# A change to a kernel

A Trainium2 kernel in raw Bass. Each change is traced through the code before it is run; then its result is given, and at the end why.

## The inputs

From the reference program:

~~~python
D_MODEL = 1024
BATCH = 1
SEQ = 512
DEPTH = 2
N_MIXERS = 2
N_A = (DEPTH + 1) // 2
N_B = DEPTH // 2
SSM_EXPAND = 2
D_INNER = SSM_EXPAND * D_MODEL
SSM_HEAD_DIM = 64
SSM_HEADS = D_INNER // SSM_HEAD_DIM
SSM_GROUPS = 8
SSM_HPG = SSM_HEADS // SSM_GROUPS
SSM_STATE = 128
CONV_K = 4
CONV_DIM = D_INNER + 2 * SSM_GROUPS * SSM_STATE
SSM_IN_DIM = D_INNER + CONV_DIM + SSM_HEADS
NORM_GROUP = D_INNER // SSM_GROUPS
CHUNK = 128
DT_MIN = 0.001
DT_MAX = 0.1
MLA_HEADS = 16
Q_LORA = 384
KV_LORA = 256
QK_NOPE = 64
QK_ROPE = 32
V_DIM = 64
QK_DIM = QK_NOPE + QK_ROPE
MLA_IN_DIM = Q_LORA + KV_LORA + QK_ROPE
ROPE_THETA = 10000.0
Q_BLOCK = 128
D_FF = 2816
EPS = 1e-6
DEPTH_2 = 1
HEAD_DIM = 64
BLOCK = 128
SWA_Q_HEADS = 8
SWA_KV_HEADS = 2
SWA_GROUP = SWA_Q_HEADS // SWA_KV_HEADS
WINDOW = 128
SWA_WIDTH = SWA_Q_HEADS * HEAD_DIM
KV_WIDTH = SWA_KV_HEADS * HEAD_DIM
LRU_WIDTH = D_MODEL // 4
LRU_BLOCKS = 8
LRU_BLOCK_W = LRU_WIDTH // LRU_BLOCKS
CONV_WIDTH = 4
LRU_C = 8.0
def setup_inputs(seed=0):
    out = dict(first_inputs(seed))
    for name, value in second_inputs(seed + 1).items():
        if name != "x":
            out[name + "_2"] = value
    return out
def setup_inputs(seed=0):
    import zlib
    import numpy as np
    out = dict(_drawn_inputs(seed))
    spreads = {}
    factors = {'mla_q_a_norm': 5.921,
     'mla_kv_a_norm': 3.462,
     'mla_q_norm': 5.507,
     'mla_k_norm': 5.454,
     'lru_ba_2': 64.0,
     'lru_bx_2': 50.66,
     'b_router_group_2': 18.292,
     'b_router_expert_2': 53.933,
     'norm_ffn_2': 2.84,
     'sinks_2': 3.836,
     'conv_b_2': 5.262}
    for name, (base, spread) in spreads.items():
        noise = np.random.default_rng([zlib.crc32(name.encode()), seed]).standard_normal(out[name].shape)
        drawn = base * np.exp(spread * noise) if base else spread * noise
        out[name] = jnp.asarray(drawn.astype(out[name].dtype))
    for name, factor in factors.items():
        out[name] = (out[name] * factor).astype(out[name].dtype)
    return out
~~~

## The kernel

This version passes the check below. Parts that the changes do not touch are left out, as marked.

~~~python
import concourse.bass as bass
import concourse.mybir as mybir
from concourse.alu_op_type import AluOpType as ALU
F32 = mybir.dt.float32
F32R = mybir.dt.float32r
I32 = mybir.dt.int32
ACT = mybir.ActivationFunctionType
AX = mybir.AxisListType.X
P = 128
T = 512
NT = T // P
D = 1024
# ... lines 13 to 18 left out
GROUPS, HG, HEAD_P, STATE = 8, 4, 64, 128
CONV_DIM = D_INNER + 2 * GROUPS * STATE
CONV_TILES = CONV_DIM // P
CONV_K = 4
SSM_HEADS = GROUPS * HG
MLA_HEADS, Q_LORA, KV_LORA, NOPE, ROPE, V_DIM = 16, 384, 256, 64, 32, 64
QK = NOPE + ROPE
HR = ROPE // 2
LQ, LK = Q_LORA // P, KV_LORA // P
# ... lines 28 to 38 left out
SLOTS = 4
UNIT = 8 * P
# ... lines 41 to 43 left out
def span(n):
    return slice(n * P, (n + 1) * P)
# ... lines 46 to 72 left out
        self.te, self.ve, self.ae, self.ge, self.se = nc.tensor, nc.vector, nc.scalar, nc.gpsimd, nc.sync
        self.base = (nc.sbuf_base + 63) // 64 * 64
# ... lines 75 to 82 left out
    def up(self, name, key, by=1):
        sem = self.sem(name)
        name, full = SHARED.get(name, name), name
        self.counts[name] += by
        self.seen[full, key] = self.counts[name]
        return sem, by
    def at(self, name, key):
        sem = self.sem(name)
        if self.values:
            return sem, self.values[name, key]
        return sem, 1
    def last(self, name):
        return self.sem(name), self.counts[SHARED.get(name, name)]
    def sb(self, name, shape, dt=F32):
        size = 4
        for n in shape[1:]:
            size *= n
        if size >= 1024:
            self.base = (self.base + 63) // 64 * 64
        self.n_names += 1
        t = self.nc.alloc_sbuf_tensor_at(f"{name}_{self.n_names}", list(shape), dt, offset=self.base)
        self.base += (size + 31) // 32 * 32
        assert self.base <= self.nc.sbuf_usable_end, (name, self.base)
        return t
    def sb_both(self, name, shape):
        at = self.base
        rounded = self.sb(name, shape, F32R)
        self.base = at
# ... lines 111 to 117 left out
    k.unit_at[stage] = len(k.units)
    k.units += units
def columns(w, c, width=P, at=0):
    return w[:, c:c + width], 0, P, at
def plan(k):
    d = k.d
    k.unit_at = {}
# ... lines 125 to 127 left out
        for half in range(2):
# ... lines 129 to 148 left out
    mla = [([columns(m_in, (LQ + LK) * P, ROPE), columns(m_in, 0, P - ROPE, ROPE)], KD, 1)]
# ... lines 150 to 167 left out
def load_unit(k, u):
    se = k.se
    if u >= SLOTS:
        se.wait_ge(*k.at("unit", u - SLOTS))
    for ap, start, stride, c in k.units[u][0]:
        n, width = ap.shape[0] // P, ap.shape[1]
# ... lines 174 to 176 left out
    ge = k.ge
# ... lines 178 to 181 left out
    ae = k.ae
# ... lines 183 to 189 left out
    te = k.te
    x_hi, x_lo = x
    hi, lo = k.w_hi[:, u % SLOTS, span(b)], k.w_lo[:, u % SLOTS, span(b)]
# ... lines 193 to 195 left out
def matmul_unit(k, u, banks, rhs, start=True, stop=True):
    te = k.te
    _, kt, mt = k.units[u]
# ... lines 199 to 204 left out
    te = k.te
# ... lines 206 to 220 left out
def gain(k, stage, m):
    return k.col("norm_w", NORM_AT[stage] * KD + m)
def norm_tensor(k, stage):
    te = k.te
# ... lines 225 to 233 left out
    ae = k.ae
# ... lines 235 to 241 left out
    ve = k.ve
# ... lines 243 to 254 left out
    ae = k.ae
# ... lines 256 to 265 left out
def residual_vector(k, tag, m, bank, gate, following=None, rows=None):
    ve = k.ve
# ... lines 268 to 276 left out
    ve = k.ve
# ... lines 278 to 285 left out
    ae = k.ae
# ... lines 287 to 292 left out
def tables(k):
# ... lines 294 to 320 left out
def setup_tiles(k):
    sb = k.sb
    k.bank = [k.nc.alloc_psum_tensor(f"bank{b}", [P, T], F32) for b in range(8)]
# ... lines 324 to 328 left out
    k.ring_at = k.base
# ... lines 330 to 332 left out
    k.nr = sb("norm_r", [P, T])
# ... lines 334 to 351 left out
    k.acs_rows = k.nc.dram_tensor("acs_rows", [SSM_HEADS, T], F32).ap()
# ... lines 353 to 356 left out
    k.table = sb("table", [P, 3, P])
    k.masks = sb("masks", [P, 5 * P])
    k.base = k.stage_at
def setup_pool(k):
    ge = k.ge
# ... lines 362 to 369 left out
    ge.affine_select(out=k.ident[:, :], in_=k.ident[:, :], compare_op=ALU.not_equal, fill=1.0, base=0, pattern=[[-1, P]],
                     channel_multiplier=1).then_inc(*k.up("const", "ident"))
    ge.affine_select(out=k.causal01[:, :], in_=k.causal01[:, :], compare_op=ALU.is_ge, fill=0.0, base=0, pattern=[[1, P]],
                     channel_multiplier=-1).then_inc(*k.up("const", "causal01"))
    for n, sign in ((1, -1), (3, 1)):
        ge.affine_select(out=masks[:, span(n)], in_=masks[:, span(n)], compare_op=ALU.is_ge, fill=NEG, base=0, pattern=[[-sign, P]],
                         channel_multiplier=sign).then_inc(*k.up("const", "masks"))
    split_pool(k, 0, 2)
def setup_sync(k):
    for tt in range(NT):
        k.se.dma_start(k.xn[:, tt, :], k.d["x"][0, span(tt), :]).then_inc(*k.up("load x", tt, 16))
def setup_scalar(k, placed):
    ae = k.ae
    ae.wait_ge(*k.at("const", "table"))
    for t, r, n, ap in placed:
        first = (t, r) == (0, 0)
# ... lines 386 to 398 left out
    ae = k.ae
# ... lines 400 to 402 left out
    ae = k.ae
# ... lines 404 to 408 left out
    te = k.te
# ... lines 410 to 418 left out
    te = k.te
    if m >= 4:
        te.wait_ge(*k.at("x", ("setup", m - 4)))
    for tt in range(NT):
        ins = te.transpose(k.bank[3 + m % 4][:, span(tt)], k.xn[:, tt, span(m)], k.ident[:, :])
    ins.then_inc(*k.up("turned", ("x", m)))
def column_tensor(k):
    te = k.te
# ... lines 427 to 429 left out
        ins = te.transpose(k.bank[6][:, span(t)], k.table[:, t, :], k.ident[:, :])
    ins.then_inc(*k.up("turned", "table"))
def setup_vector(k):
    ve = k.ve
# ... lines 434 to 459 left out
    ve = k.ve
    ve.tensor_copy(k.x[:, m, :], k.bank[3 + m % 4][:, :]).then_inc(*k.up("x", ("setup", m)))
def column_vector(k):
    ve = k.ve
# ... lines 464 to 469 left out
    k.base = k.mod_end_at if with_mod else k.stage_at
# ... lines 471 to 486 left out
    u0 = k.unit_at[stage]
    split_pool(k, u0 + 2, u0 + 2 * HALF_UNITS + 2)
def ffn_tensor(k, stage):
    te = k.te
    for half in range(2):
        u0, down = ffn_units(k, stage, half)
# ... lines 493 to 533 left out
    ae = k.ae
    for half in range(2):
        u0, down = ffn_units(k, stage, half)
# ... lines 537 to 559 left out
    ae = k.ae
# ... lines 561 to 565 left out
    ve = k.ve
    for half in range(2):
        u0, down = ffn_units(k, stage, half)
# ... lines 569 to 600 left out
    ve = k.ve
# ... lines 602 to 607 left out
    ve = k.ve
# ... lines 609 to 613 left out
    k.base = k.stage_at
# ... lines 615 to 621 left out
    ae = k.ae
    if (tiles, j) != ((0, 1), 0):
        before = (tiles, j - 1) if j else ((tiles[0] - 2, tiles[1] - 2), HALF_FF)
# ... lines 625 to 630 left out
    ve = k.ve
# ... lines 632 to 639 left out
    te = k.te
    te.wait_ge(*k.at("mod added", ((6, 7), HALF_FF)))
    for n in range(first, last):
        ins = te.matmul(k.bank[7 if n < MOD_EARLY else 0][:, n:n + SUM_COPIES], k.mod_acc[:, span(n)], k.ones[:, 0:SUM_COPIES], start=True, stop=True)
    ins.then_inc(*k.up("mod summed", last))
def mod_take_vector(k, first, last):
    ve = k.ve
# ... lines 647 to 649 left out
    ve = k.ve
# ... lines 651 to 658 left out
    te = k.te
# ... lines 660 to 663 left out
def projection_vector(k, tag, u0, gate, bank=lambda m: DOWN_BANKS[m % 2]):
# ... lines 665 to 673 left out
    ae = k.ae
# ... lines 675 to 677 left out
    ae.activation(e, e, ACT.Exp, scale=-1.0).then_inc(*k.up("softplus a", (key, 1)))
# ... lines 679 to 681 left out
    ve = k.ve
# ... lines 683 to 694 left out
    sb = k.sb
    k.base = k.stage_at
# ... lines 697 to 721 left out
def ssm_sync(k):
    se = k.se
# ... lines 724 to 740 left out
def ssm_sums_sync(k, g, c):
    se = k.se
    if g or c >= 2:
        before = (g, c - 2) if c >= 2 else (g - 1, c + 2)
# ... lines 745 to 747 left out
    sums = k.acs_rows[g * HG:(g + 1) * HG, span(c)]
    se.dma_start(k.acs_b[:, c % 2, :, :], sums.partition_broadcast(P)).then_inc(*k.up(f"acs load {c % 2}", (g, c), 16))
def ssm_pool(k):
    ge = k.ge
# ... lines 752 to 754 left out
    ge.affine_select(out=k.pick[:, :], in_=k.pick[:, :], compare_op=ALU.not_equal, fill=1.0, base=-(P - 1), pattern=[[0, P]],
                     channel_multiplier=1).then_inc(*k.up("pick", 1))
# ... lines 757 to 783 left out
    ge = k.ge
# ... lines 785 to 790 left out
    te = k.te
    u0 = k.unit_at["ssm"]
# ... lines 793 to 801 left out
        ins = te.transpose(k.bank[5][:, P + c * SSM_HEADS:P + (c + 1) * SSM_HEADS], k.acs_t[:, span(c)], k.ident[0:SSM_HEADS, 0:SSM_HEADS])
# ... lines 803 to 852 left out
    te = k.te
# ... lines 854 to 864 left out
        ins = block(k, u, n, SSM_OUT_BANKS[m], (k.y_hi[:, t, :], k.y_lo[:, t, :]), t == 0, t == 2 * KD - 1)
# ... lines 866 to 868 left out
    te = k.te
    grp = k.grp[:, g % 2]
    if g or c:
        before = (g, c - 1) if c else (g - 1, NT - 1)
# ... lines 873 to 883 left out
    te = k.te
# ... lines 885 to 895 left out
        ins = te.matmul(o, k.xdt[:, h, :], k.lt[:, h, :], start=c == 0, stop=True)
# ... lines 897 to 902 left out
    ae, d = k.ae, k.d
    u0 = k.unit_at["ssm"]
# ... lines 905 to 972 left out
    u0 = ssm_unit(k, GROUPS, 0)
# ... lines 974 to 976 left out
    ae = k.ae
# ... lines 978 to 980 left out
    ae = k.ae
# ... lines 982 to 986 left out
def ssm_take_scalar(k, g, n):
    ae = k.ae
# ... lines 989 to 991 left out
    else:
# ... lines 993 to 995 left out
        ae.activation(k.conv[:, n % 2, :], k.u[:, n % 2, CONV_K - 1:], ACT.Identity, bias=k.col("ssm_conv_b", tile),
                      scale=k.col("ssm_conv_w", CONV_TILES * 3 + tile)).then_inc(*k.up("conv tap", (g, n)))
def ssm_silu_scalar(k, g, n):
    ae = k.ae
# ... lines 1000 to 1007 left out
    ve = k.ve
    u0 = k.unit_at["ssm"]
# ... lines 1010 to 1053 left out
    u0 = ssm_unit(k, GROUPS, 0)
# ... lines 1055 to 1090 left out
    ve = k.ve
# ... lines 1092 to 1104 left out
    ve = k.ve
# ... lines 1106 to 1111 left out
        ins = ve.scalar_tensor_tensor(k.conv[:, b, :], k.u[:, b, i:i + T], k.col("ssm_conv_w", CONV_TILES * i + tile), k.conv[:, b, :], ALU.mult, ALU.add)
        ins.then_inc(*(k.up("conv", (g, n)) if i == CONV_K - 2 else k.up("conv step", (g, n, i))))
def ssm_seg_vector(k, g, c):
    ve = k.ve
# ... lines 1116 to 1122 left out
def ssm_decays_vector(k, g, c, unit):
    ve = k.ve
# ... lines 1125 to 1139 left out
    ve.tensor_tensor(k.lt[:, :, :], k.seg[:, :, :], k.bank[2][:, 2 * P:3 * P].unsqueeze(1).broadcast_to([P, HG, P]), ALU.mult).then_inc(*k.up("lt", (g, c)))
# ... lines 1141 to 1143 left out
    ve = k.ve
# ... lines 1145 to 1154 left out
    ve = k.ve
# ... lines 1156 to 1164 left out
    ve = k.ve
# ... lines 1166 to 1169 left out
class RowAttention:
    def __init__(self, k, window=False, turns=1, lo_at=None, prob_at=None, like=None):
        self.k, self.window, self.turns = k, window, turns
# ... lines 1173 to 1207 left out
    def scores_tensor(self, key, banks, q, kk, extra, before=None):
        k, te = self.k, self.k.te
# ... lines 1210 to 1219 left out
    def scores_vector(self, key, turn, banks, scale, sink=None):
        k, ve = self.k, self.k.ve
        for b, tiles in enumerate(self.score_banks()):
# ... lines 1223 to 1225 left out
            ve.tensor_reduce(self.top[:, turn, i:i + len(tiles)], scores, AX, ALU.max).then_inc(*k.up("top", (key, b)))
        ve.wait_ge(*k.last("top"))
        top = self.top[:, turn, :]
        if sink is not None:
            ve.tensor_tensor(top, top, sink.broadcast_to([P, NT]), ALU.max).then_inc(*k.up("top", (key, "sink")))
            ve.wait_ge(*k.last("top"))
        ve.tensor_scalar(self.less[:, turn, :], top, -scale, None, ALU.mult).then_inc(*k.up("less", key))
    def weights_scalar(self, key, turn, banks, scale, sink=None, before=None, before_banks=3):
        k, ae = self.k, self.k.ae
# ... lines 1235 to 1243 left out
    def sums_vector(self, key, turn, sink=False):
        k, ve = self.k, self.k.ve
# ... lines 1246 to 1253 left out
    def weights_pool(self, key, turn):
        k, ge = self.k, self.k.ge
        ge.wait_ge(*k.at("sum", key))
        for i in range(NT):
            own = self.own_weights(turn, i)
            ge.tensor_scalar(own, own, self.total[:, turn, i:i + 1], None, ALU.mult).then_inc(*k.up("normal weights", key))
    def weights_vector(self, key, turn):
        k, ve = self.k, self.k.ve
# ... lines 1262 to 1265 left out
    def turn_tensor(self, key, turn, b, bank, normal="normal weights"):
        k, te = self.k, self.k.te
        te.wait_ge(*k.at(normal, key))
        for j, i0, n, at in self.turn_banks()[b]:
# ... lines 1270 to 1274 left out
    def turned(self, t, turn, b):
        return t[:, turn % self.turns, b * T:b * T + self.turned_width(b)]
    def turned_scalar(self, key, turn, b, bank):
        k, ae = self.k, self.k.ae
        ae.wait_ge(*k.at("T", (key, b)))
        ae.activation(self.turned(self.turned_hi, turn, b), k.bank[bank][:, 0:self.turned_width(b)], ACT.Copy).then_inc(*k.up("turned hi", (key, b)))
    def turned_vector(self, key, turn, b, bank):
        k, ve = self.k, self.k.ve
        ve.wait_ge(*k.at("turned hi", (key, b)))
        ve.tensor_tensor(self.turned(self.turned_lo, turn, b), k.bank[bank][:, 0:self.turned_width(b)],
                         self.turned(self.turned_hi, turn, b).bitcast(F32), ALU.subtract).then_inc(*k.up("turned lo", (key, b)))
    def output_tensor(self, key, turn, bank, first, value):
        k, te = self.k, self.k.te
# ... lines 1288 to 1292 left out
        for m, (b, j, i, n, at) in enumerate(pieces):
            if b not in ready:
                te.wait_ge(*k.at("turned lo", (key, b)))
# ... lines 1296 to 1298 left out
            for p, (w, x) in enumerate(((v_hi, hi), (v_hi, lo), (v_lo, hi))):
                ins = te.matmul(out[:, i * P:(i + n) * P], w, x, start=first and m == 0 and p == 0, stop=not first and m == len(pieces) - 1 and p == 2)
        ins.then_inc(*k.up("PV", key))
SCORE_BANKS, TURN_BANKS, OUT_BANK = (2, 3, 4), (5, 6, 4), 7
def mla_tiles(k):
    sb = k.sb
    k.base = o_at = k.mod_end_at
    k.o_hi = sb("o_hi", [P, KD, T], F32R)
# ... lines 1307 to 1313 stand in the diff
    k.freq = sb("freq", [P, HR])
    k.ss = sb("ss", [P, 3 * NT])
    k.rr = sb("rr", [P, 3 * NT])
    k.attention = RowAttention(k, lo_at=k.sum_at, prob_at=k.h_at)
    k.cos = sb("cos", [P, NT, HR])
    k.sin = sb("sin", [P, NT, HR])
    k.base = o_at
    k.krt = sb("krt", [ROPE, T])
    k.pos_row = sb("pos_row", [NT, P], I32)
    k.pos_f = sb("pos_f", [NT, P])
# ... lines 1324 to 1348 stand in the diff
    norm_tensor(k, "mla")
    te.wait_ge(*k.at("angle", "pos f"))
    te.transpose(k.bank[3][:, 0:NT], k.pos_f[:, :], k.ident[0:NT, 0:NT]).then_inc(*k.up("turned", "positions"))
    busy_tensor(k, 4, 8)
    for m in range(2, LQ + LK + 1):
        te.wait_ge(*k.at("latent", m - 2))
        matmul_unit(k, u0 + m, [m % 2], k.h)
        if m == 2:
            for tt in range(NT):
                ins = te.transpose(k.bank[2][:, tt * ROPE:(tt + 1) * ROPE], k.krt[:, span(tt)], k.ident[0:ROPE, 0:ROPE])
            ins.then_inc(*k.up("turned", "k rope"))
# ... lines 1360 to 1362 left out
        elif m == 4:
            mla_squares_tensor(k, "q_a", 2)
    mod_sum_tensor(k, 0, 4)
    mla_squares_tensor(k, "kv_a", 0)
# ... lines 1367 to 1378 stand in the diff
            mod_sum_tensor(k, 14 + 7 * h, 21 + 7 * h)
        if h < MLA_HEADS:
            for name in ("k", "q"):
                te.wait_ge(*k.at(name + "t lo", h))
            k.attention.scores_tensor(h, SCORE_BANKS, lambda i: [k.qt[:, half, span(i)] for half in range(2)],
                                      lambda j, n: [k.kt[:, half, j * P:(j + n) * P] for half in range(2)], lambda i, j, n: causal_keys(k, i),
                                      before=(lambda b: k.at("turned lo", (h - 2, 2)) if b == 2 and h >= 2 else k.at("weights", (h - 1, b))) if h else None)
        if h:
# ... lines 1387 to 1394 stand in the diff
            mod_sum_tensor(k, at, at + 10)
        if h:
            if h < MLA_HEADS:
                te.wait_ge(*k.at("weights", (h, 2)))
            k.attention.turn_tensor(h - 1, (h - 1) % 2, 2, TURN_BANKS[2])
        if h + 1 < MLA_HEADS:
            mla_turn_tensor(k, h + 1)
        if h:
            mla_output_tensor(k, h - 1)
    te.wait_ge(*k.at("o lo", MLA_HEADS // 2 - 1))
    projection_tensor(k, "mla", u0 + LQ + LK + 1, lambda n: (k.o_hi[:, n, :], k.o_lo[:, n, :]))
def mla_squares_tensor(k, name, m):
# ... lines 1407 to 1427 stand in the diff
            te.wait_ge(*k.at(name + "t lo", h - 1))
        elif name == "q":
            te.wait_ge(*k.at("k rope", 0))
        for tt in range(NT):
            ins = te.transpose(k.bank[TURN_BANKS[b]][0:QK, span(tt)], t[:, tt, :], k.ident[:, :])
        ins.then_inc(*k.up("turned " + name, h))
def causal_keys(k, i):
    at = 2 if i else 3
    return [(k.ident_r[:, :], k.causal_r[:, at * P:(at + 2) * P])]
def mla_output_tensor(k, h):
    te = k.te
    first = h % 2 == 0
# ... lines 1440 to 1442 left out
        te.wait_ge(*k.at("mod", ("sum", MOD_EARLY)))
    te.wait_ge(*k.at("vn", h))
    k.attention.output_tensor(h, h % 2, OUT_BANK, first, lambda j: [flat((k.v_first if first else k.v_second)[:, half, j, :, :]) for half in range(2)])
def mla_scalar(k):
# ... lines 1447 to 1452 stand in the diff
    ae.dma_start(k.wkv[:, :, :], d["mla_w_kv_b"][0].rearrange("(k p) m -> p k m", p=P)).then_inc(*k.up("load mla", "all", 16))
    exp_tables(k)
    inverse_rms_scalar(k, "mla", D, 7)
    ae.wait_ge(*k.at("angle", 9))
    ae.activation(k.sin[:, :, :], k.sin[:, :, :], ACT.Sin).then_inc(*k.up("angles", 0))
    ae.activation(k.cos[:, :, :], k.cos[:, :, :], ACT.Sin).then_inc(*k.up("angles", 1))
    exp_tables(k)
    mla_square_scalar(k, "q_a", 0)
    ae.wait_ge(*k.at("turned", "k rope"))
    ae.activation(k.rope_sq[:, :, :], k.rope_bank, ACT.Square).then_inc(*k.up("sq q", "k rope"))
    mla_square_scalar(k, "q_a", 1)
    mla_inverse_scalar(k, "k rope", NT, ROPE)
    mla_square_scalar(k, "q_a", 2)
    mla_latent_rms_scalar(k, "q_a", 6, LQ)
    mla_square_scalar(k, "kv_a", 0)
# ... lines 1468 to 1477 stand in the diff
        if h:
            for b in range(2):
# ... lines 1480 to 1487 stand in the diff
            mla_turned_scalar(k, h - 1, 2)
        if h + 1 < MLA_HEADS:
            mla_turn_scalar(k, h + 1)
        if h + 2 < MLA_HEADS:
            mla_inverse_scalar(k, h + 2, 3 * NT, NOPE)
        if h and h % 2 == 0:
            ae.wait_ge(*k.at("PV", h - 1))
            ae.activation(k.o_hi[:, h // 2 - 1, :], k.bank[OUT_BANK][:, :], ACT.Copy).then_inc(*k.up("o hi", h // 2 - 1))
    projection_scalar(k, "mla", u0 + LQ + LK + 1)
def mla_square_scalar(k, name, m):
    ae, k0 = k.ae, 0 if name == "q_a" else LQ
    ae.wait_ge(*k.at("latent", 1 + k0 + m))
    if name == "kv_a":
        ae.wait_ge(*k.at("ones read", ("q_a", m)))
    ae.activation(k.squares[name, m], k.latent[:, k0 + m, :], ACT.Square).then_inc(*k.up("square", (name, m)))
def mla_latent_rms_scalar(k, name, bank, n):
    ae, r = k.ae, k.latent_r[name]
    ae.wait_ge(*k.at("ones read", (name, n - 1)))
    ae.activation(r, k.bank[bank][:, :], ACT.Ln, bias=k.eps[:, 0:1], scale=1.0 / (n * P)).then_inc(*k.up("log", name))
    ae.wait_ge(*k.last("log"))
    ae.activation(r, r, ACT.Exp, scale=-0.5).then_inc(*k.up("inverse rms", name))
def mla_turned_scalar(k, h, b):
    if h and b == 0:
        k.ae.wait_ge(*k.at("PV", h - 1))
    k.attention.turned_scalar(h, h % 2, b, TURN_BANKS[b])
def mla_inverse_scalar(k, key, cols, n):
    ae = k.ae
    ae.wait_ge(*k.at("sums", key))
# ... lines 1516 to 1529 stand in the diff
    ae.copy(k.vst[:, h % 2, :, :], k.kv_bank[:, :, NOPE:]).then_inc(*k.up("v stored", h))
def mla_turn_scalar(k, h):
    ae = k.ae
    for t, name, b in ((k.kt, "k", 0), (k.qt, "q", 1)):
        ae.wait_ge(*k.at("turned " + name, h))
# ... lines 1535 to 1541 stand in the diff
    split_vector(k, u0 + 2)
# ... lines 1543 to 1548 stand in the diff
    mla_latent_vector(k, 1, 0)
    split_vector(k, u0 + 4)
    mla_angles_vector(k)
    mla_latent_vector(k, 2, 1)
    split_vector(k, u0 + 5)
    ve.wait_ge(*k.at("sq q", "k rope"))
    ve.tensor_reduce(k.ss[:, 0:NT], k.rope_sq[:, :, :], AX, ALU.add).then_inc(*k.up("sums", "k rope"))
    ve.wait_ge(*k.at("rr", "k rope"))
    kr = k.kr[:, :, :]
    ve.tensor_tensor(kr, k.rope_bank, k.rr[:, 0:NT].unsqueeze(2).broadcast_to([P, NT, ROPE]), ALU.mult).then_inc(*k.up("k rope", 0))
    ve.wait_ge(*k.last("k rope"))
    ve.wait_ge(*k.at("load gains", "all"))
    ve.tensor_tensor(kr, kr, k.gain[:, 1, NOPE:QK].unsqueeze(1).broadcast_to([P, NT, ROPE]), ALU.mult).then_inc(*k.up("k rope", 1))
    mla_latent_vector(k, 3, 2)
    split_vector(k, u0 + 6)
    mla_latent_vector(k, 4, LQ)
    split_vector(k, u0 + 7)
# ... lines 1566 to 1576 stand in the diff
        if h < MLA_HEADS:
            k.attention.scores_vector(h, h % 2, SCORE_BANKS, QK ** -0.5)
        if h:
            for b in range(2):
                k.attention.turned_vector(h - 1, (h - 1) % 2, b, TURN_BANKS[b])
        if h < MLA_HEADS:
            k.attention.sums_vector(h, h % 2)
        if h + 2 < MLA_HEADS:
# ... lines 1585 to 1591 left out
        if h and h % 2 == 0:
            pair = h // 2 - 1
            ve.wait_ge(*k.at("o hi", pair))
            ve.tensor_tensor(k.o_lo[:, pair, :], k.bank[OUT_BANK][:, :], k.o_hi[:, pair, :].bitcast(F32), ALU.subtract).then_inc(*k.up("o lo", pair))
    mod_take_vector(k, MOD_EARLY, 48)
    mod_end_vector(k)
    projection_vector(k, "mla", k.unit_at["mla"] + LQ + LK + 1, lambda m: 1.0)
def mla_latent_vector(k, place, m):
    ve = k.ve
    dst, rows = (k.latent[:, m, :], P) if m < LQ + LK else (k.krt[:, :], ROPE)
    ve.wait_ge(*k.at("unit", k.unit_at["mla"] + place))
    ve.tensor_tensor(dst, k.bank[place % 2][0:rows, :], k.nr[0:rows, :], ALU.mult).then_inc(*k.up("latent", place))
def mla_scaled_vector(k, name, k0, n):
    ve = k.ve
# ... lines 1606 to 1611 stand in the diff
    for n in range(HR):
        k.ve.memset(k.freq[:, n:n + 1], float(inv_freq[n])).then_inc(*k.up("angle", "freq"))
def mla_angles_vector(k):
    ve = k.ve
    ve.wait_ge(*k.at("turned", "positions"))
    ve.tensor_copy(k.pos[:, :], k.bank[3][:, 0:NT]).then_inc(*k.up("angle", "pos"))
    ve.wait_ge(*k.last("angle"))
    angle, turns = k.angle[:, 0], k.angle[:, 1]
    full = [P, NT, HR]
    ve.tensor_tensor(angle, k.pos[:, :].unsqueeze(2).broadcast_to(full), k.freq[:, :].unsqueeze(1).broadcast_to(full), ALU.mult).then_inc(*k.up("angle", 0))
    ve.wait_ge(*k.last("angle"))
    ve.tensor_scalar(turns, angle, 1.0 / (2 * PI), 12582912.0, ALU.mult, ALU.add).then_inc(*k.up("angle", 1))
    ve.wait_ge(*k.last("angle"))
    ve.tensor_scalar(turns, turns, -12582912.0, None, ALU.add).then_inc(*k.up("angle", 2))
    ve.wait_ge(*k.last("angle"))
    ve.scalar_tensor_tensor(angle, turns, -TWO_PI_HI, angle, ALU.mult, ALU.add).then_inc(*k.up("angle", 3))
    ve.wait_ge(*k.last("angle"))
    ve.scalar_tensor_tensor(angle, turns, -TWO_PI_LO, angle, ALU.mult, ALU.add).then_inc(*k.up("angle", 4))
    ve.wait_ge(*k.last("angle"))
    ve.tensor_scalar(k.sin[:, :, :], angle, 3.1415925, -3.1415925, ALU.min, ALU.max).then_inc(*k.up("angle", 5))
    ve.wait_ge(*k.last("angle"))
    ve.tensor_scalar(angle, angle, PI / 2, None, ALU.add).then_inc(*k.up("angle", 6))
    ve.wait_ge(*k.last("angle"))
    ve.tensor_scalar(turns, angle, PI, -2 * PI, ALU.is_gt, ALU.mult).then_inc(*k.up("angle", 7))
    ve.wait_ge(*k.last("angle"))
# ... lines 1637 to 1667 stand in the diff
def mla_pool(k):
    ge, u0 = k.ge, k.unit_at["mla"]
    split_pool(k, u0 + 2, u0 + LQ + LK + 1)
# ... lines 1671 to 1706 stand in the diff
    ge.wait_ge(*k.at("v stored", h))
    if h >= 2:
        ge.wait_ge(*k.at("PV", h - 2))
    ge.tensor_copy(hi, k.vst[:, h % 2, :, :]).then_inc(*k.up("vn", (h, "hi")))
    ge.wait_ge(*k.last("vn"))
    ge.tensor_tensor(lo, k.vst[:, h % 2, :, :], hi.bitcast(F32), ALU.subtract).then_inc(*k.up("vn", h))
# ... lines 1713 to 1715 left out
HEADS = [("swa", q, kv) for q in range(SWA_HEADS // SWA_KV) for kv in range(SWA_KV)] + [("fox", i, e) for i in range(FOX_HEADS // 2) for e in range(2)]
# ... lines 1717 to 1721 left out
Y_PARTS = {"y a": (0, 4), "y b": (4, 2), "y c": (6, 2)}
def mixer_tiles(k):
    sb = k.sb
    k.base = k.stage_at
# ... lines 1726 to 1734 left out
    at = k.base
    k.dist = sb("dist", [P, 3 * P])
    k.window = sb("window", [P, 3 * P])
    after, k.base = k.base, at
    k.y_last = sb("y_last", [P, T])
    k.base = after
# ... lines 1741 to 1747 left out
    at = k.base
    k.gates = sb("gates", [P, 2, 2, P])
    k.um = sb("u", [P, CONV_K - 1 + T])
    k.base = at
# ... lines 1752 to 1756 left out
    after, k.base = k.base, k.h_at
# ... lines 1758 to 1760 left out
    k.base = after
def mixer_sync(k):
    se, d, u0 = k.se, k.d, k.unit_at["mixer"]
    for u in range(u0, u0 + SLOTS):
        load_unit(k, u)
    se.wait_ge(*k.at("gates set", 0))
    se.dma_start(k.bf[:, :], d["fox_bf_2"].rearrange("a h -> h a")).then_inc(*k.up("load mixer", "all", 16))
    se.dma_start(k.sinks[:, :], d["sinks_2"][0].partition_broadcast(P)).then_inc(*k.up("load mixer", "all", 16))
    for n, w in enumerate(("lru_wa_2", "lru_wx_2")):
        for blk in range(LRU // LB):
            q = blk % (P // LB) * LB
            se.dma_start(k.gates[q:q + LB, n, blk * LB // P, q:q + LB], d[w][0, blk]).then_inc(*k.up("load gates", "all", 16))
# ... lines 1773 to 1778 left out
def projected(k, n):
    j = MIXER_ORDER[n]
    return k.at("logits", 0) if j == N_TILES else k.at("qk lo", n) if j in Q_TILES + K_TILES else k.at("proj", n)
def swa_head(s):
    _, q, kv = HEADS[s]
    return q + 4 * kv
def mixer_pool(k):
    ge, u0 = k.ge, k.unit_at["mixer"]
# ... lines 1787 to 1790 left out
    for sign, base in ((1, P), (-1, -1)):
        ge.wait_ge(*k.last("window set"))
        ge.affine_select(out=k.window[:, :], in_=k.window[:, :], compare_op=ALU.is_ge, fill=NEG, base=base,
                         pattern=[[-sign, 3 * P]], channel_multiplier=sign).then_inc(*k.up("window set", "all"))
# ... lines 1795 to 1803 left out
        for half in range(2):
            fill_pool(k, k.vals[:, t, half, :, 1, :], 0.0, "zeros set")
    split_pool(k, u0 + 4, k.unit_at["moe"] + 2)
def mixer_tensor(k):
    te, u0 = k.te, k.unit_at["mixer"]
    norm_tensor(k, "mixer")
    first_units(k, "mixer", (u0, u0 + 1), (0, 1))
    for n in range(2, N_TILES + 1):
        te.wait_ge(*projected(k, n - 2))
# ... lines 1813 to 1815 left out
        if n in (4, 9):
            c = (4, 9).index(n)
            te.wait_ge(*k.at("lru conv", c))
            if c == 0:
                te.wait_ge(*k.at("load gates", "all"))
# ... lines 1821 to 1825 left out
        if n == FIRST_STEP - 1:
            for t, j in enumerate(V_TILES):
# ... lines 1828 to 1830 left out
                ins.then_inc(*k.up("turned", ("v", t)))
# ... lines 1832 to 1843 left out
def mixer_step_tensor(k, s):
    te = k.te
# ... lines 1846 to 1865 left out
    if 1 <= s <= len(HEADS):
        rows, _, turns = rows_of(k, s - 1)
        for b in range(len(turns)):
            if turns[b] == 1 and HEADS[s - 2][0] == "swa":
                te.wait_ge(*projected(k, N_TILES - 1))
            elif s >= 2:
                te.wait_ge(*k.at("turned lo", (("mix", s - 2), b)))
# ... lines 1873 to 1876 left out
    te = k.te
# ... lines 1878 to 1891 left out
    te = k.te
# ... lines 1893 to 1896 left out
def mixer_out_first_tensor(k):
    te, u0 = k.te, k.unit_at["mixer"] + N_TILES + 1
    k0, n_tiles = Y_PARTS["y b"]
# ... lines 1900 to 1906 left out
    te, u0 = k.te, k.unit_at["mixer"] + N_TILES + 1
# ... lines 1908 to 1923 left out
    ae, u0 = k.ae, k.unit_at["mixer"]
# ... lines 1925 to 1969 left out
def mixer_step_scalar(k, s):
    ae = k.ae
# ... lines 1972 to 1975 left out
    if 1 <= s <= len(HEADS):
        rows, _, turns = rows_of(k, s - 1)
# ... lines 1978 to 1994 left out
def y_squares_scalar(k, name):
    ae = k.ae
    k0, n = Y_PARTS[name]
# ... lines 1998 to 2014 left out
def y_hi_scalar(k, name):
    ae = k.ae
    k0, n = Y_PARTS[name]
# ... lines 2018 to 2021 left out
    ae = k.ae
# ... lines 2023 to 2045 left out
        ae.activation(sc, la, ACT.Exp, scale=2.0).then_inc(*k.up("lru a2", c))
# ... lines 2047 to 2165 left out
def mixer_step_vector(k, s):
# ... lines 2167 to 2173 left out
    if 1 <= s <= len(HEADS):
        before, _, turns = rows_of(k, s - 1)
# ... lines 2176 to 2184 left out
def y_scale_vector(k, name):
    ve = k.ve
    k0, n = Y_PARTS[name]
# ... lines 2188 to 2203 left out
TURN = {unit: n for n, unit in enumerate(UNITS_USED)}
# ... lines 2205 to 2271 left out
def moe_load(k, b, i, expert):
    se, d, n = k.se, k.d, TURN[b, i]
# ... lines 2274 to 2282 left out
def moe_sync(k):
    se = k.se
# ... lines 2285 to 2687 left out
def slot_weights_vector(k):
    ve = k.ve
    by_tile = lambda t: t.rearrange("p (t c) b -> p t c b", c=2)
# ... lines 2691 to 2795 left out
def build(nc, ins, out, values):
# ... lines 2797 to 2846 left out
    table = {}
# ... lines 2848 to 2870 left out
~~~

## The check

Each version is built for the chip and then run in the instruction-level simulator with its race detector on. The run must end, and the outputs must be finite and agree with the reference within bounds. A version can fail by a data race, a semaphore race, a deadlock, NaN or inf, wrong values, a read of memory that it has not written, or a refusal by the build. The simulator fills memory that was never written with NaN and refuses most reads of bytes that still belong to an earlier tile.

## Change 1, to the kernel above

~~~diff
--- before.py
+++ after.py
@@ -1307,7 +1307,8 @@
     k.o_lo = sb("o_lo", [P, KD, T], F32R)
     k.wq = sb("wq", [P, LQ, MLA_HEADS * QK])
     k.wkv = sb("wkv", [P, LK, MLA_HEADS * (NOPE + V_DIM)])
-    k.gain = sb("gain", [P, 2, QK])
+    k.kc = sb("kc", [P, NT, QK])
+    k.gain_col = sb("gain_col", [QK, 3])
     k.pos = sb("pos", [P, NT])
     k.latent = sb("latent", [P, LQ + LK, T])
     k.t4 = sb("t4", [P, 4, NT, HR])
@@ -1324,25 +1325,38 @@
     k.angle = sb("angle", [P, 2, NT, HR])
     k.rope_sq = sb("rope_sq", [P, NT, ROPE])
     k.kr = sb("kr", [P, NT, ROPE])
+    k.gain = sb("gain", [P, 2, QK])
     k.base = k.h_at + 2 * 11 * P * 4
-    k.qc = sb("qc", [P, NT, QK])
-    k.kc = sb("kc", [P, NT, QK])
+    k.qc = [sb("qc", [P, NT, 2, QK])]
     k.vst = sb("vst", [P, 2, NT, V_DIM])
     k.v_first = sb("v_first", [P, 2, NT, 2, V_DIM], F32R)
     k.v_second = sb("v_second", [P, 2, NT, 2, V_DIM], F32R)
     k.qt = sb("qt", [QK, 2, T], F32R)
     k.kt = sb("kt", [QK, 2, T], F32R)
     assert k.base <= k.h_end
+    k.base = k.ring_at + late_out_unit(k) % SLOTS * UNIT * 4
+    k.qc.append(sb("qc", [P, NT, 2, QK]))
+    k.turns = k.nr[:, :].rearrange("p (n a c) -> p n a c", n=4, a=2 * NT)
     sq4 = flat(k.nsq[:, :, :])
     by_tile = lambda t, n: t.rearrange("p (a b) -> p a b", a=n)
-    k.q_bank, k.kv_bank = by_tile(k.bank[0][:, 0:NT * QK], NT), by_tile(k.bank[1][:, :], NT)
+    k.q_banks = [by_tile(k.bank[b][:, 0:NT * QK], NT) for b in (0, 3)]
+    k.kv_bank = by_tile(k.bank[1][:, :], NT)
     k.rope_bank = by_tile(k.bank[2][:, 0:NT * ROPE], NT)
     k.squares = {("q_a", 0): k.nsq[:, 0, :], ("q_a", 1): k.nsq[:, 1, :], ("q_a", 2): k.nacc[:, :], ("kv_a", 0): k.nsq[:, 0, :], ("kv_a", 1): k.nsq[:, 1, :]}
     k.latent_r = {"q_a": k.nht[:, 0, :], "kv_a": k.nht[:, 1, :]}
     k.q_sq, k.k_sq = by_tile(sq4[:, 0:NT * QK], NT), by_tile(sq4[:, T:T + NT * NOPE], NT)
 def mla_sync(k):
     for u in range(k.unit_at["mla"], k.unit_at["ffn11"]):
+        if u == late_out_unit(k):
+            k.se.wait_ge(*k.at("turned q", MLA_HEADS - 1))
         load_unit(k, u)
+def late_out_unit(k):
+    return k.unit_at["mla"] + LQ + LK + 1 + SLOTS - 1
+def q_bank(k, s):
+    return k.q_banks[1 if s == 1 else 0]
+def query_at(k, s):
+    first = 2 * NT // 2 * (s % 2)
+    return k.qc[s // 2 % 2][:, :, :, :].rearrange("p a b c -> p (a b) c")[:, first:first + NT, :]
 def mla_tensor(k):
     te, u0 = k.te, k.unit_at["mla"]
     first_units(k, "mla", (u0, u0 + 1), (0, 1))
@@ -1367,12 +1381,13 @@
     mla_squares_tensor(k, "kv_a", 1)
     te.wait_ge(*k.at("load mla", "all"))
     te.wait_ge(*k.at("latent scaled", ("q_a", LQ - 1)))
-    mla_project_tensor(k, 0, "q")
+    mla_queries_tensor(k, 0)
     te.wait_ge(*k.at("latent scaled", ("kv_a", LK - 1)))
-    mla_project_tensor(k, 0, "kv")
+    mla_keys_tensor(k, 0)
     mod_sum_tensor(k, 4, 14)
-    mla_project_tensor(k, 1, "q")
-    mla_project_tensor(k, 1, "kv")
+    mla_queries_tensor(k, 1)
+    mla_queries_tensor(k, 2)
+    mla_keys_tensor(k, 1)
     mla_turn_tensor(k, 0)
     for h in range(MLA_HEADS + 1):
         if h < 2:
@@ -1387,8 +1402,9 @@
             for b in range(2):
                 k.attention.turn_tensor(h - 1, (h - 1) % 2, b, TURN_BANKS[b])
         if h + 2 < MLA_HEADS:
-            mla_project_tensor(k, h + 2, "q")
-            mla_project_tensor(k, h + 2, "kv")
+            if h + 3 < MLA_HEADS:
+                mla_queries_tensor(k, h + 3)
+            mla_keys_tensor(k, h + 2)
         elif h < MLA_HEADS:
             at = MOD_EARLY + 10 * (h + 2 - MLA_HEADS)
             te.wait_ge(*k.at("normal", (MLA_HEADS - 1, "kv")))
@@ -1407,21 +1423,33 @@
     bank, n = (6, LQ) if name == "q_a" else (5, LK)
     k.te.wait_ge(*k.at("square", (name, m)))
     k.te.matmul(k.bank[bank][:, :], k.ones[:, :], k.squares[name, m], start=m == 0, stop=m == n - 1).then_inc(*k.up("ones read", (name, m)))
-def mla_project_tensor(k, h, name):
+def mla_queries_tensor(k, s):
     te = k.te
-    out, k0, n, w, width = (k.q_bank, 0, LQ, k.wq, QK) if name == "q" else (k.kv_bank, LQ, LK, k.wkv, NOPE + V_DIM)
+    if s >= 2:
+        te.wait_ge(*k.at("normal", (s - 2, "q")))
+    for t in range(2):
+        tt, out = 2 * (s % 2) + t, q_bank(k, s)[:, 2 * t:2 * t + 2, :].rearrange("p a b -> p (a b)")
+        for m in range(LQ):
+            ins = te.matmul(out, k.latent[:, m, span(tt)], k.wq[:, m, s // 2 * 2 * QK:(s // 2 + 1) * 2 * QK], start=m == 0, stop=m == LQ - 1)
+    ins.then_inc(*k.up("projected q", s))
+def mla_keys_tensor(k, h):
+    te, width = k.te, NOPE + V_DIM
     if h:
-        te.wait_ge(*k.at("normal", (h - 1, name)))
-        if name == "kv":
-            te.wait_ge(*k.at("v stored", h - 1))
+        te.wait_ge(*k.at("normal", (h - 1, "kv")))
+        te.wait_ge(*k.at("v stored", h - 1))
     for tt in range(NT):
-        for m in range(n):
-            ins = te.matmul(out[:, tt, :], k.latent[:, k0 + m, span(tt)], w[:, m, (h ^ 1) * width:((h ^ 1) + 1) * width], start=m == 0, stop=m == n - 1)
-    ins.then_inc(*k.up("projected " + name, h))
+        for m in range(LK):
+            ins = te.matmul(k.kv_bank[:, tt, :], k.latent[:, LQ + m, span(tt)], k.wkv[:, m, (h ^ 1) * width:((h ^ 1) + 1) * width], start=m == 0, stop=m == LK - 1)
+    ins.then_inc(*k.up("projected kv", h))
 def mla_turn_tensor(k, h):
     te = k.te
-    for t, name, b in ((k.kc, "k", 0), (k.qc, "q", 1)):
-        te.wait_ge(*k.at(name + "c", h))
+    query = k.qc[h // 2 % 2][:, :, 1 - h % 2, :]
+    for t, name, b in ((k.kc[:, :, :], "k", 0), (query, "q", 1)):
+        if name == "k":
+            te.wait_ge(*k.at("normal", (h, "kv")))
+            te.wait_ge(*k.at("kc", "rope"))
+        else:
+            te.wait_ge(*k.at("qc", h // 2 * 2 + 1))
         if h >= 2:
             te.wait_ge(*k.at("turned lo", (h - 2, b)))
         elif h:
@@ -1447,6 +1475,8 @@
     ae, d, u0 = k.ae, k.d, k.unit_at["mla"]
     ae.wait_ge(*k.at("x", (("ffn10", 1), KD - 1)))
     ae.dma_start(k.pos_row[:, :], d["positions"].rearrange("a (c p) -> (a c) p", p=P)).then_inc(*k.up("load positions", "all", 16))
+    for n, name in enumerate(("mla_q_norm", "mla_k_norm")):
+        ae.dma_start(k.gain_col[:, n:n + 1], d[name].rearrange("a h -> h a")).then_inc(*k.up("load gains", "columns", 16))
     ae.dma_start(k.gain[:, 0, :], d["mla_q_norm"][0].partition_broadcast(P)).then_inc(*k.up("load gains", "all", 16))
     ae.dma_start(k.gain[:, 1, :], d["mla_k_norm"][0].partition_broadcast(P)).then_inc(*k.up("load gains", "all", 16))
     ae.dma_start(k.wq[:, :, :], d["mla_w_q_b"][0].rearrange("(k p) m -> p k m", p=P)).then_inc(*k.up("load mla", "all", 16))
@@ -1468,10 +1498,13 @@
     mla_square_scalar(k, "kv_a", 1)
     mla_latent_rms_scalar(k, "kv_a", 5, LK)
     mla_query_scalar(k, 0)
+    mla_inverse_scalar(k, -1, 2 * NT, NOPE)
+    mla_query_scalar(k, 1)
     mla_keys_scalar(k, 0)
     mla_inverse_scalar(k, 0, 3 * NT, NOPE)
-    mla_query_scalar(k, 1)
+    mla_query_scalar(k, 2)
     mla_keys_scalar(k, 1)
+    ae.wait_ge(*k.at("gain column", 1))
     mla_turn_scalar(k, 0)
     mla_inverse_scalar(k, 1, 3 * NT, NOPE)
     for h in range(MLA_HEADS + 1):
@@ -1480,8 +1513,8 @@
                 mla_turned_scalar(k, h - 1, b)
         if h < MLA_HEADS:
             k.attention.weights_scalar(h, h % 2, SCORE_BANKS, QK ** -0.5, before=h - 2 if h >= 2 else None)
-        if h + 2 < MLA_HEADS:
-            mla_query_scalar(k, h + 2)
+        if h + 3 < MLA_HEADS:
+            mla_query_scalar(k, h + 3)
         if h + 2 < MLA_HEADS:
             mla_keys_scalar(k, h + 2)
         if h:
@@ -1516,14 +1549,16 @@
     ae.activation(k.rr[:, 0:cols], k.ss[:, 0:cols], ACT.Ln, scale=1.0 / n, bias=k.eps[:, 0:1]).then_inc(*k.up("rr log", key))
     ae.wait_ge(*k.last("rr log"))
     ae.activation(k.rr[:, 0:cols], k.rr[:, 0:cols], ACT.Exp, scale=-0.5).then_inc(*k.up("rr", key))
-def mla_query_scalar(k, h):
+def mla_query_scalar(k, s):
     ae = k.ae
-    ae.wait_ge(*k.at("projected q", h))
-    ae.wait_ge(*k.at("sums", h - 1 if h else "k rope"))
-    ae.activation(k.q_sq, k.q_bank, ACT.Square).then_inc(*k.up("sq q", h))
+    ae.wait_ge(*k.at("projected q", s))
+    ae.wait_ge(*k.at("sums", s - 2 if s else "k rope"))
+    ae.activation(k.q_sq, q_bank(k, s), ACT.Square).then_inc(*k.up("sq q", s))
 def mla_keys_scalar(k, h):
     ae = k.ae
     ae.wait_ge(*k.at("projected kv", h))
+    if h:
+        ae.wait_ge(*k.at("sums", h - 1))
     ae.activation(k.k_sq, k.kv_bank[:, :, 0:NOPE], ACT.Square).then_inc(*k.up("sq k", h))
     if h >= 2:
         ae.wait_ge(*k.at("vn", h - 2))
@@ -1535,7 +1570,10 @@
         if h:
             ae.wait_ge(*k.at("S", (h - 1, 2)))
             ae.wait_ge(*k.at(name + "t lo", h - 1))
-        ae.copy(t[:, 0, :], k.bank[TURN_BANKS[b]][0:QK, :]).then_inc(*k.up(name + "t hi", h))
+        if name == "k":
+            ae.copy(t[:, 0, :], k.bank[TURN_BANKS[b]][0:QK, :]).then_inc(*k.up("kt hi", h))
+        else:
+            ae.activation(t[:, 0, :], k.bank[TURN_BANKS[b]][0:QK, :], ACT.Copy, scale=k.gain_col[:, 2:3]).then_inc(*k.up("qt hi", h))
 def mla_vector(k):
     ve = k.ve
     u0 = k.unit_at["mla"]
@@ -1543,6 +1581,7 @@
     ve.wait_ge(*k.at("load positions", "all"))
     ve.tensor_copy(k.pos_f[:, :], k.pos_row[:, :]).then_inc(*k.up("angle", "pos f"))
     mla_frequencies_vector(k)
+    mla_gain_vector(k)
     ve.wait_ge(*k.at("inverse rms", "mla"))
     mla_latent_vector(k, 0, LQ + LK)
     split_vector(k, u0 + 3)
@@ -1566,11 +1605,12 @@
     mla_scaled_vector(k, "q_a", 0, LQ)
     mla_latent_vector(k, 5, LQ + 1)
     mla_scaled_vector(k, "kv_a", LQ, LK)
-    for h in range(2):
-        mla_sums_vector(k, h)
-        if h:
+    for i in range(-1, 2):
+        mla_sums_vector(k, i)
+        if i == 1:
+            ve.wait_ge(*k.last("gain column"))
             mla_turn_vector(k, 0)
-        mla_normalise_vector(k, h)
+        mla_normalise_vector(k, i)
     for h in range(MLA_HEADS + 1):
         if h == 1:
             mod_take_vector(k, 0, MOD_EARLY)
@@ -1606,6 +1646,11 @@
     ve.wait_ge(*k.at("inverse rms", name))
     for m in range(n):
         ve.scalar_tensor_tensor(k.latent[:, k0 + m, :], k.latent[:, k0 + m, :], k.col(name, m), k.latent_r[name], ALU.mult, ALU.mult).then_inc(*k.up("latent scaled", (name, m)))
+def mla_gain_vector(k):
+    ve = k.ve
+    ve.memset(k.gain_col[NOPE:QK, 2:3], 1.0).then_inc(*k.up("gain column", 0))
+    ve.wait_ge(*k.at("load gains", "columns"))
+    ve.tensor_tensor(k.gain_col[0:NOPE, 2:3], k.gain_col[0:NOPE, 0:1], k.gain_col[0:NOPE, 1:2], ALU.mult).then_inc(*k.up("gain column", 1))
 def mla_frequencies_vector(k):
     import numpy as np
     inv_freq = np.float32(1.0) / np.float32(10000.0) ** (np.arange(0, ROPE, 2, dtype=np.float32) / np.float32(ROPE))
@@ -1637,31 +1682,42 @@
     ve.tensor_tensor(angle, angle, turns, ALU.add).then_inc(*k.up("angle", 8))
     ve.wait_ge(*k.last("angle"))
     ve.tensor_scalar(k.cos[:, :, :], angle, 3.1415925, -3.1415925, ALU.min, ALU.max).then_inc(*k.up("angle", 9))
-def mla_sums_vector(k, h):
-    ve = k.ve
-    ve.wait_ge(*k.at("sq q", h))
-    ve.wait_ge(*k.at("sq k", h))
-    ve.wait_ge(*k.at("rr", h - 1 if h else "k rope"))
-    ve.tensor_reduce(k.ss[:, 0:NT], k.q_sq[:, :, 0:NOPE], AX, ALU.add).then_inc(*k.up("sums", (h, 0)))
-    ve.tensor_reduce(k.ss[:, NT:2 * NT], k.q_sq[:, :, NOPE:QK], AX, ALU.add).then_inc(*k.up("sums", (h, 1)))
-    ve.tensor_reduce(k.ss[:, 2 * NT:3 * NT], k.k_sq, AX, ALU.add).then_inc(*k.up("sums", (h, 2)))
-    ve.wait_ge(*k.last("sums"))
-    ve.tensor_scalar(k.ss[:, NT:2 * NT], k.ss[:, NT:2 * NT], float(NOPE // ROPE), None, ALU.mult).then_inc(*k.up("sums", h))
-def mla_normalise_vector(k, h):
-    ve = k.ve
+def mla_sums_vector(k, i):
+    ve, s = k.ve, i + 1
+    if i >= 0:
+        ve.wait_ge(*k.at("sq k", i))
+    ve.wait_ge(*k.at("rr", i - 1 if s else "k rope"))
+    if s < MLA_HEADS:
+        ve.wait_ge(*k.at("sq q", s))
+        ve.tensor_reduce(k.ss[:, 0:NT], k.q_sq[:, :, 0:NOPE], AX, ALU.add).then_inc(*k.up("sums", (i, 0)))
+        ve.tensor_reduce(k.ss[:, NT:2 * NT], k.q_sq[:, :, NOPE:QK], AX, ALU.add).then_inc(*k.up("sums", (i, 1)))
+    if i >= 0:
+        ve.tensor_reduce(k.ss[:, 2 * NT:3 * NT], k.k_sq, AX, ALU.add).then_inc(*k.up("sums", i))
+    if s < MLA_HEADS:
+        ve.wait_ge(*k.last("sums"))
+        ve.tensor_scalar(k.ss[:, NT:2 * NT], k.ss[:, NT:2 * NT], float(NOPE // ROPE), None, ALU.mult).then_inc(*k.up("sums", i))
+def mla_normalise_vector(k, i):
+    ve, s = k.ve, i + 1
     by = lambda n, width: k.rr[:, n * NT:(n + 1) * NT].unsqueeze(2).broadcast_to([P, NT, width])
-    ve.wait_ge(*k.at("rr", h))
-    if h:
-        ve.wait_ge(*k.at("turned q", h - 1))
-        ve.wait_ge(*k.at("turned k", h - 1))
-    ve.tensor_tensor(k.qc[:, :, 0:NOPE], k.q_bank[:, :, 0:NOPE], by(0, NOPE), ALU.mult).then_inc(*k.up("normal", (h, "q")))
-    ve.tensor_tensor(k.qc[:, :, NOPE:QK], k.q_bank[:, :, NOPE:QK], by(1, ROPE), ALU.mult).then_inc(*k.up("normal", (h, "q")))
-    ve.tensor_tensor(k.kc[:, :, 0:NOPE], k.kv_bank[:, :, 0:NOPE], by(2, NOPE), ALU.mult).then_inc(*k.up("normal", (h, "kv")))
+    ve.wait_ge(*k.at("rr", i))
+    if s < MLA_HEADS:
+        if s >= 4:
+            ve.wait_ge(*k.at("turned q", s // 2 * 2 - 3))
+        query, bank = query_at(k, s), q_bank(k, s)
+        ve.tensor_tensor(query[:, :, 0:NOPE], bank[:, :, 0:NOPE], by(0, NOPE), ALU.mult).then_inc(*k.up("normal", (i, "q")))
+        ve.tensor_tensor(query[:, :, NOPE:QK], bank[:, :, NOPE:QK], by(1, ROPE), ALU.mult).then_inc(*k.up("normal", (i, "q")))
+    if i >= 1:
+        ve.wait_ge(*k.at("turned k", i - 1))
+    if i >= 0:
+        ve.tensor_tensor(k.kc[:, :, 0:NOPE], k.kv_bank[:, :, 0:NOPE], by(2, NOPE), ALU.mult).then_inc(*k.up("normal", (i, "kv")))
 def mla_turn_vector(k, h):
     ve = k.ve
     for t, name, b in ((k.kt, "k", 0), (k.qt, "q", 1)):
         ve.wait_ge(*k.at(name + "t hi", h))
-        ve.tensor_tensor(t[:, 1, :], k.bank[TURN_BANKS[b]][0:QK, :], t[:, 0, :].bitcast(F32), ALU.subtract).then_inc(*k.up(name + "t lo", h))
+        if name == "k":
+            ve.tensor_tensor(t[:, 1, :], k.bank[TURN_BANKS[b]][0:QK, :], t[:, 0, :].bitcast(F32), ALU.subtract).then_inc(*k.up("kt lo", h))
+        else:
+            ve.scalar_tensor_tensor(t[:, 1, :], k.bank[TURN_BANKS[b]][0:QK, :], k.gain_col[:, 2:3], t[:, 0, :].bitcast(F32), ALU.mult, ALU.subtract).then_inc(*k.up("qt lo", h))
 def fill_pool(k, out, value, name):
     p, n, width = out.shape
     k.ge.tensor_scalar(out, k.ones[0:p, 0:width].unsqueeze(1).broadcast_to([p, n, width]), value, 0.0, ALU.mult, ALU.add).then_inc(*k.up(name, "fill"))
@@ -1671,36 +1727,42 @@
     ge.wait_ge(*k.at("k rope", 1))
     ge.wait_ge(*k.at("angles", 1))
     split_pool(k, u0 + LQ + LK + 1, u0 + LQ + LK + 3)
-    mla_rotate_pool(k, k.kr[:, :, :], k.kc[:, :, NOPE:QK], "kc", "rope", k.at("unit", u0 + LQ + LK))
+    mla_rotate_pool(k, k.kr[:, :, :], k.kc[:, :, NOPE:QK], [t[:, :, :] for t in (k.cos, k.sin, k.cos, k.sin)], "kc", "rope")
     for half in range(2):
         for n, values in enumerate((k.v_first, k.v_second)):
             fill_pool(k, values[:, half, :, n, :], 0.0, "vn")
-    mla_normalise_pool(k, 0)
-    mla_normalise_pool(k, 1)
+    mla_tables_pool(k)
+    for s in range(3):
+        mla_queries_pool(k, s)
     for h in range(MLA_HEADS):
         mla_values_pool(k, h)
         k.attention.weights_pool(h, h % 2)
-        if h + 2 < MLA_HEADS:
-            mla_normalise_pool(k, h + 2)
+        if h + 3 < MLA_HEADS:
+            mla_queries_pool(k, h + 3)
     split_pool(k, u0 + LQ + LK + 3, k.unit_at["ffn11"] + 2)
-def mla_rotate_pool(k, x, out, name, key, free=None):
+def mla_rotate_pool(k, x, out, tables, name, key):
     ge = k.ge
     x1, x2 = x[:, :, 0:HR], x[:, :, HR:ROPE]
-    for n, (half, table) in enumerate(((x1, k.cos), (x2, k.sin), (x2, k.cos), (x1, k.sin))):
-        ge.tensor_tensor(k.t4[:, n], half, table[:, :, :], ALU.mult).then_inc(*k.up("rotate", (key, n)))
+    for n, half in enumerate((x1, x2, x2, x1)):
+        ge.tensor_tensor(k.t4[:, n], half, tables[n], ALU.mult).then_inc(*k.up("rotate", (key, n)))
     ge.wait_ge(*k.last("rotate"))
-    if free:
-        ge.wait_ge(*free)
     ge.tensor_tensor(out[:, :, 0:HR], k.t4[:, 0], k.t4[:, 1], ALU.subtract).then_inc(*k.up(name, (key, 1)))
     ge.tensor_tensor(out[:, :, HR:ROPE], k.t4[:, 2], k.t4[:, 3], ALU.add).then_inc(*k.up(name, key))
     ge.wait_ge(*k.last(name))
-def mla_normalise_pool(k, h):
+def mla_tables_pool(k):
     ge = k.ge
-    ge.wait_ge(*k.at("normal", (h, "kv")))
-    ge.tensor_tensor(k.qc[:, :, :], k.qc[:, :, :], k.gain[:, 0, :].unsqueeze(1).broadcast_to([P, NT, QK]), ALU.mult).then_inc(*k.up("qc", (h, 0)))
-    ge.tensor_tensor(k.kc[:, :, 0:NOPE], k.kc[:, :, 0:NOPE], k.gain[:, 1, 0:NOPE].unsqueeze(1).broadcast_to([P, NT, NOPE]), ALU.mult).then_inc(*k.up("kc", h))
-    ge.wait_ge(*k.last("qc"))
-    mla_rotate_pool(k, k.qc[:, :, NOPE:QK], k.qc[:, :, NOPE:QK], "qc", h)
+    ge.wait_ge(*k.at("latent", LQ + LK))
+    ge.wait_ge(*k.at("load gains", "all"))
+    first, second = (k.gain[:, 0, NOPE + n * HR:NOPE + (n + 1) * HR].unsqueeze(1).broadcast_to([P, NT, HR]) for n in range(2))
+    for n, (table, gains) in enumerate(((k.cos, first), (k.sin, second), (k.cos, second), (k.sin, first))):
+        for x in range(2):
+            ge.tensor_tensor(k.turns[:, n, x:2 * NT:2, :], table[:, :, :], gains, ALU.mult).then_inc(*k.up("query tables", 0))
+    ge.wait_ge(*k.last("query tables"))
+def mla_queries_pool(k, s):
+    ge, first = k.ge, s % 2 * NT
+    ge.wait_ge(*k.at("normal", (s - 1, "q")))
+    x = query_at(k, s)[:, :, NOPE:QK]
+    mla_rotate_pool(k, x, x, [k.turns[:, n, first:first + NT, :] for n in range(4)], "qc", s)
 def mla_values_pool(k, h):
     ge = k.ge
     hi, lo = ((k.v_first, k.v_second)[h % 2][:, half, :, 1 - h % 2, :] for half in range(2))
~~~

### Trace

1. The hunks, in order.
- `mla_tiles`: `k.gain` leaves the area after `wkv`; `kc` [P,4,96] and `gain_col` [96,3] take its place. `gain` moves into the overlay at `o_at`. `qc` becomes two [P,4,2,96] buffers, one in the h region and one in a ring slot. `k.turns` views `nr`. Queries get banks 0 and 3.
- `mla_sync`: the load of unit u0+9 waits for "turned q" 15.
- `mla_tensor`: queries are projected by step s (two heads, two token tiles); keys by head.
- `mla_turn_tensor`: new waits on "normal", "kc" rope and "qc".
- `mla_scalar`: two more DMAs on "load gains" under key "columns", an extra inverse for -1, and a scaled copy for qt.
- `mla_vector`: `mla_gain_vector`, sums and normalise over i from -1, a scaled subtract for qt.
- `mla_pool`: the rotate loses its `free` wait; `mla_tables_pool` and `mla_queries_pool` replace the normalise calls.

2. Sizes in the h region. `k.base = h_at + 2*11*128*4` = h_at+11264. `qc` takes 4·2·96·4 = 3072 bytes, where the old `qc` plus `kc` took 1536 each, so the total is unchanged. `vst` takes 2048 and ends at 16384. `v_first` and `v_second` take 4096 each (16384 to 24576). `qt` and `kt` take 4096 each, ending at 32768. The assert holds as before.

3. The second `qc`. Its slot is (u0+9)%4, the slot of u0+5, with 4096 bytes for 3072. Its first writer is `mla_normalise_vector(1)` (s=2), on a queue that already waited for unit u0+5 in `mla_latent_vector(k, 5, LQ + 1)`. The last reader is the turn of head 15 (15//2%2 = 1), and the load of u0+9 waits for "turned q" 15. Pool splits only u0+6 and u0+7 before its head loop. The ring's declaration is left out; its layout is taken from the `UNIT * 4` stride.

4. Indices. For s=3, pair 1, tiles 2 and 3 are projected into bank entries (0,1) and (2,3), each entry pair holding two heads. `query_at(3)` gives rows 4 to 7 of (a b), which are tiles 2 and 3. Head h reads `1 - h % 2`, matching the `h ^ 1` order of the keys. `turns[:, n, x:8:2]` fills both heads of every tile. The products are x1·cos·g1, x2·sin·g2, x2·cos·g2 and x1·sin·g1, as rotation after gain needs. The key's nope gain moves to the query through the product in column 2, and the rope rows get 1.0. The values agree.

5. Banks and reuse. Queries(0) writes bank 0 after "latent scaled" (q_a, 2), which follows latent 4's read. Queries(1) uses bank 3, whose positions were read before latent 2. Scores of head 0 reach bank 3 only after "qc" 1, which follows "normal" (0,"q"). Queries(2) waits for (0,"q"), later on the Vector queue than (-1,"q"). Step 4 overwrites `qc[0]` after "turned q" 4-3 = 1; step 6 waits for 3. Both are the last reader of their buffer.

6. Could the start deadlock? Tensor: q0, kv0, q1, then q2 waits for normal 0. Scalar: square 0, inverse -1, square 1, keys 0, inverse 0. Vector: sums -1, normal -1, sums 0 (needs "sq q" 1, "sq k" 0, "rr" -1), normal 0. That frees q2 and kv1. Turn 0 needs "qc" 1, which Pool makes after "normal" (0,"q"). Vector turn 0 precedes normal 1, and scalar turn 0 precedes inverse 1. No cycle appears. For i=15 the query parts are skipped by `s < MLA_HEADS`; inverse 15 still reads old but written `ss` columns.

7. `gain_col`. Memset on partitions 64 to 95 and a product on 0 to 63 are legal starts. Who guarantees that columns 0 and 1 have landed? Vector does `wait_ge(*k.at("load gains", "columns"))`. `up` adds to one count per name: the two column DMAs bring it to 32, the two `k.gain` DMAs with key "all" to 64. So the wait is for 32 on a semaphore that four DMAs raise by 16 each.

8. Is anything between the column DMAs and the `gain` DMAs? The printed lines issue all four back to back on the Activation queue, with no wait. The Trainium skill's DMA page says completion is not FIFO per issuing engine, and that two DMAs in flight sharing one semaphore can satisfy a threshold meant for the earlier one. Early engine completions of the `gain` loads can help make 32 while part of column 1 is still unwritten. The later wait for "all" comes only at "k rope" 1, after `mla_gain_vector` has read the columns. Before the change every wait printed on this name used "all", the full total. The wait at 32 can therefore be met by different increments, a semaphore race at the start of the stage.

9. The removed `free`. It was `k.at("unit", u0 + LQ + LK)`, unit u0+5, taken inside the rope rotation and before `fill_pool` of `v_first` and `v_second`. Those buffers lie at h_at+16384 onward, inside h. What now holds the fills? Pool has waited for "k rope" 1, "angles" 1 and the splits of u0+6 and u0+7, whose slots need only units u0+2 and u0+3 finished. "k rope" 1 comes before latent 3. The wait on "latent" 5 sits in `mla_tables_pool`, after the fills. Tensor's `matmul_unit(k, u0 + m, [m % 2], k.h)` for m = 4 and 5 reads `k.h` with nothing ordering it against the zero fills. This is a second fault, a data race, later than step 8 in the stage.

10. Remaining places. `turns` overwrites `nr` only after "latent" 5, its last printed reader in the stage. `gain` in the overlay ends near o_at+5376, over `o_hi` pair 2, written long after its readers. `t4` reuse is closed by the trailing `ge.wait_ge(*k.last(name))`. The SBUF growth beyond `wkv` is about 800 bytes; the total cannot be formed.

11. Weighing. Two faults stand: the threshold of 32 on "load gains", shared by four unordered DMAs, and the fills over h before units u0+4 and u0+5 are done. The semaphore wait executes near the beginning of the Vector part, before the latents, so it is met first. The data race would be the report if the detector took DMAs of one queue as ordered. The forecast is a semaphore race.

Verdict before the run: it fails with a semaphore race (chance of passing: 4 in 100).

### Result

The version failed with a semaphore race.

~~~text
SemaphoreRace: DVE (I-16067) waits for semaphore $180 load_gains >= 32, which can be met by Activation (I-15435) (incremented it to 16), Activation (I-15436) (incremented it to 32) and also by Activation (I-15437) (incremented it to 48), Activation (I-15438) (incremented it to 64): on hardware the wait may pass after either.
~~~

## Trying a fix

Step 8 found this: I-16067 is the wait at 32 in `mla_gain_vector`, I-15435 and I-15436 are the column loads, and I-15437 and I-15438 the `k.gain` loads. Waiting for all 64 cures it. The patch also restores the unit wait that step 9 misses.

~~~diff
--- before.py
+++ after.py
@@ -1650,5 +1650,5 @@
     ve = k.ve
     ve.memset(k.gain_col[NOPE:QK, 2:3], 1.0).then_inc(*k.up("gain column", 0))
-    ve.wait_ge(*k.at("load gains", "columns"))
+    ve.wait_ge(*k.at("load gains", "all"))
     ve.tensor_tensor(k.gain_col[0:NOPE, 2:3], k.gain_col[0:NOPE, 0:1], k.gain_col[0:NOPE, 1:2], ALU.mult).then_inc(*k.up("gain column", 1))
 def mla_frequencies_vector(k):
@@ -1729,4 +1729,5 @@
     split_pool(k, u0 + LQ + LK + 1, u0 + LQ + LK + 3)
     mla_rotate_pool(k, k.kr[:, :, :], k.kc[:, :, NOPE:QK], [t[:, :, :] for t in (k.cos, k.sin, k.cos, k.sin)], "kc", "rope")
+    ge.wait_ge(*k.at("unit", u0 + LQ + LK))
     for half in range(2):
         for n, values in enumerate((k.v_first, k.v_second)):
~~~

A wait at 64 can be met only when all four loads have landed, and Activation issues them without needing this Vector wait. Pool now fills the value buffers after unit u0+5 has read `k.h`; from Pool the units need only splits issued earlier, so no cycle appears. No space or semaphore is added. The main risk is a fault in left-out lines, such as the ring's layout or the order of sums and normalisation in the head loop. Chance of passing: 80 in 100.

The patched version passed the check.

The run confirms that both waits together pass. It does not test the unit wait alone, so the second fault stays unproven by message, and the patched version was not run on a chip. Waiting for the full 64 cures the first fault. The product of the gain columns now also waits for the two `k.gain` loads. A separate name for the column loads, in `mla_scalar` and `mla_gain_vector`, would avoid that.

## Why change 1 failed

The rule is in the Trainium skill's DMA page: completion is not FIFO per issuing engine, so a partial count on a semaphore that several DMAs in flight share does not name its DMAs. Before the change every printed wait on this name asked for the full total. A chip could read an unlanded gain column in the product; that is not run.

The second rule: a wait also orders every later instruction of its queue, so the removed `free` kept the zero fills behind the reads of `k.h`.

The trace in hindsight. The forecast was right. Steps 7 and 8 decided it. The result settles that the detector does not take the completion increments of these DMAs as ordered because one queue issued them, the doubt left in step 11.

Step 6 holds where it says "inverse 15 still reads old but written `ss` columns": columns 0 to 7 were written by earlier steps. Step 3 is false in one sentence: Pool does not split only u0+6 and u0+7 before its head loop, since `split_pool(k, u0 + 2, u0 + LQ + LK + 1)` comes first and covers u0+2 to u0+5. This does not touch the forecast.

Step 9's second fault was reported by no run; the patched version orders the fills by the wait on unit u0+5 before them. Steps 3 and 10 rested on left-out lines: the ring's declaration and the SBUF total. The pass shows no fault there.

To carry over. When a change adds DMAs to a semaphore that others in flight also raise and waits for a partial count, check whether that count can be met by the later ones. When a wait is removed, check every later write on that engine that it also ordered.
